# A change to a kernel

A Trainium2 kernel in raw Bass. Each change is traced through the code before it is run; then its result is given, and at the end why.

## The inputs

From the reference program:

~~~python
D_MODEL = 1024
BATCH = 1
SEQ = 512
DEPTH = 2
GRID_W = 64
CTX_LEN = 256
N_EVEN = (DEPTH + 1) // 2
N_ODD = DEPTH // 2
EPS = 1e-6
ROPE_BASE = 10000.0
RET_HEADS = 4
RET_DK = 128
RET_DV = 128
RET_CHUNK = 128
RET_QK = RET_HEADS * RET_DK
RET_VW = RET_HEADS * RET_DV
LRU_WIDTH = 512
LRU_BLOCKS = 8
LRU_BLOCK = LRU_WIDTH // LRU_BLOCKS
LRU_CONV = 4
LRU_C = 8.0
AB_SPLITS = (RET_QK, 2 * RET_QK, 2 * RET_QK + RET_VW, 2 * RET_QK + 2 * RET_VW,
             2 * RET_QK + 2 * RET_VW + LRU_WIDTH)
AB_IN = 2 * RET_QK + 2 * RET_VW + 2 * LRU_WIDTH
AB_MIX = RET_VW + LRU_WIDTH
MLA_HEADS = 16
MLA_NOPE = 64
MLA_ROPE = 32
MLA_V = 64
MLA_Q_RANK = 384
MLA_KV_RANK = 256
MLA_IN = MLA_Q_RANK + MLA_KV_RANK + MLA_ROPE
MLA_Q_BLOCK = 128
MLA_SCALE = (MLA_NOPE + MLA_ROPE) ** -0.5
MOE_GROUPS = 4
MOE_PER_GROUP = 8
MOE_EXPERTS = MOE_GROUPS * MOE_PER_GROUP
MOE_TOPK = 2
MOE_HIDDEN = 512
MOE_BLOCK = 128
kernel_name = 'hybrid_retention_rglru_mla_hmoe_dit'
~~~

The reference program's inputs, by name, type and shape:

~~~text
x: float32 [1, 512, 1024]
c: float32 [1, 1024]
ctx: float32 [1, 256, 1024]
c_ctx: float32 [1024]
ada_w: float32 [2, 1024, 6144]
ada_b: float32 [2, 6144]
norm_g: float32 [2, 2, 1024]
ab_w_in: float32 [1, 1024, 3072]
ab_w_out: float32 [1, 1024, 1024]
ret_decay_logit: float32 [1, 2, 4]
lru_conv_w: float32 [1, 4, 512]
lru_conv_b: float32 [1, 512]
lru_gate_w: float32 [1, 2, 2, 8, 64, 64]
lru_gate_b: float32 [1, 2, 2, 512]
lru_lambda: float32 [1, 2, 512]
mla_w_in: float32 [1, 1024, 672]
mla_q_norm_g: float32 [1, 384]
mla_kv_norm_g: float32 [1, 256]
mla_w_uq: float32 [1, 384, 1536]
mla_w_ukv: float32 [1, 256, 2048]
mla_w_out: float32 [1, 1024, 1024]
moe_group_w: float32 [2, 1024, 4]
moe_group_b: float32 [2, 4]
moe_expert_w: float32 [2, 1024, 32]
moe_expert_b: float32 [2, 32]
moe_w_gate: float32 [2, 32, 1024, 512]
moe_w_up: float32 [2, 32, 1024, 512]
moe_w_down: float32 [2, 32, 512, 1024]
final_norm_g: float32 [1024]
~~~

## The kernel

This version passes the check below. Parts that the changes do not touch are left out, as marked.

~~~python
import math
from contextlib import ExitStack
import numpy as np
import concourse.bass as bass
from concourse import mybir
F32 = mybir.dt.float32
I32 = mybir.dt.int32
ALU = mybir.AluOpType
ACT = mybir.ActivationFunctionType
AX = mybir.AxisListType.X
P = 128
DM = 1024
SEQ = 512
CTX = 256
TOK = CTX + SEQ
DEPTH = 2
KD = DM // P
CT = CTX // P
NT = TOK // P
# ... lines 20 to 22 left out
RH, RD = 4, 128
LW = 512
LT = LW // P
# ... lines 26 to 29 left out
AH, NOPE, ROPE, VD = 16, 64, 32, 64
QR, KVR = 384, 256
MLA_SCALE = (NOPE + ROPE) ** -0.5
G, EPG = 4, 8
E = G * EPG
HID = 512
HT_N = HID // P
CAP = P
ROUTES = G + E
BLOCKS = E + 2 * NT - 1
class Chain:
    def __init__(self, eng, sem, base=0):
        self.eng, self.sem, self.n = eng, sem, base
# ... lines 43 to 57 left out
    def sb(self, name, shape, dt=F32):
        return self.stack.enter_context(self.nc.sbuf_tensor(f"{self.tag}_{name}", shape, dt))
    def ps(self, name, shape, dt=F32):
        return self.stack.enter_context(self.nc.psum_tensor(f"{self.tag}_{name}", shape, dt))
    def sem(self, name):
        self.sems.append(self.nc.alloc_semaphore(f"{self.tag}_{name}"))
        return self.sems[-1]
# ... lines 65 to 67 left out
    V = nc.vector
# ... lines 69 to 88 left out
def carve(space):
    used = [0]
    def piece(_name, shape):
        size = math.prod(shape[1:])
        part = space[:, used[0]:used[0] + size]
        used[0] += size
        if len(shape) == 3:
            return part.rearrange("p (a b) -> p a b", a=shape[1])
        if len(shape) == 4:
            return part.rearrange("p (a b c) -> p a b c", a=shape[1], b=shape[2])
        return part
    return piece
class RowNorm:
# ... lines 102 to 110 left out
    def square(self, act, t):
# ... lines 112 to 115 left out
        nc.scalar.activation(self.junk[:], self.c.X[:, self.t0 + t, :], ACT.Square,
                             accum_out=self.ms[:, col]).then_inc(self.sq_done, 1)
        act.wait_ge(self.sq_done, t + 1)
        nc.scalar.activation(self.root[:, col], self.ms[:, col], ACT.Sqrt, scale=1.0 / DM,
                             bias=self.eps[:]).then_inc(self.root_done, 1)
# ... lines 121 to 124 left out
class NormModulate(RowNorm):
    def __init__(self, nc, c, a, s, layer, sub, t0, x_ready, h_out=None, sb=None, hT_free=None,
                 pairs=1, logits=None):
        sb = sb or s.sb
# ... lines 129 to 135 left out
        self.tp = [s.ps(f"ntp{i}", [P, 4, P]) for i in range(2 * pairs)]
# ... lines 137 to 141 left out
        self.m_ready, self.m_done, self.scaled, self.h_done, self.tr_done, self.ev_act, self.ev_dve = (
            s.sem(n) for n in ("norm_m_ready", "norm_m_done", "norm_scaled", "norm_h_done", "norm_tr_done", "norm_ev_act", "norm_ev_dve"))
# ... lines 144 to 161 left out
    def logits(self, pe, t):
# ... lines 163 to 185 left out
        V = self.nc.vector
# ... lines 187 to 194 left out
    def scale(self, dve, link, t):
        self.inverse(dve, link, t)
        st = 1 if self.t0 + t < CT else 0
        if t >= self.HB:
            dve.wait_ge(self.tr_done, 2 * (t - self.HB) + 2)
            if self.h_out is not None:
                dve.wait_ge(self.h_stored[t % self.HB], 16 * (t // self.HB))
        self.nc.vector.scalar_tensor_tensor(out=self.h[:, t % self.HB, :], in0=self.c.X[:, self.t0 + t, :],
                                            scalar=self.rstd[:, t:t + 1], in1=self.mb[:, st, 1, :],
                                            op0=ALU.mult, op1=ALU.mult).then_inc(self.scaled, 1)
# ... lines 205 to 211 left out
    def transpose(self, pe, t):
        pe.wait_ge(self.h_done, t + 1)
        for half in range(2):
            if t >= self.pairs:
                pe.wait_ge(self.ev_dve if half else self.ev_act, t - self.pairs + 1)
            for j in range(4):
                k = 4 * half + j
                last = self.nc.tensor.transpose(self.bank(t, half)[:, j, :], self.h[:, t % self.HB, k * P:(k + 1) * P],
                                                self.c.ident[:])
            last.then_inc(self.tr_done, 1)
    def first_half(self, act, t):
# ... lines 223 to 225 left out
        self.nc.scalar.copy(self.c.hT[:, 0:4, t * P:(t + 1) * P], self.bank(t, 0)[:]).then_inc(self.ev_act, 1)
    def second_half(self, eng, t, copy=None):
        if t == 0 and self.hT_free:
            self.hT_free(eng)
        eng.wait_ge(self.tr_done, 2 * t + 2)
        (copy or self.nc.vector.tensor_copy)(self.c.hT[:, 4:8, t * P:(t + 1) * P], self.bank(t, 1)[:]).then_inc(self.ev_dve, 1)
# ... lines 232 to 242 left out
def load_rows(eng, c, a, ready):
    for t in range(NT):
        rows = a["ctx"][0, t * P:(t + 1) * P, :] if t < CT else a["x"][0, (t - CT) * P:(t - CT + 1) * P, :]
        eng.dma_start(c.X[:, t, :], rows).then_inc(ready[t], 16)
def ab_project(nc, c, a, k, hT, rows, u, yT, space):
    with Scope(nc, "abp") as s:
        S = 2
# ... lines 250 to 255 left out
        RI = s.sb("ri", [P, 4 * TOK])
        R, I = ([RI[:, (2 * n + i) * TOK:(2 * n + i + 1) * TOK] for i in range(2)] for n in range(2))
# ... lines 258 to 278 left out
        bias0, bias = gt[:, 0:512], s.sb("bias", [P, 512])
# ... lines 280 to 282 left out
        scale, shift = s.sb("scale", [P, 2, KD]), s.sb("shift", [P, 2, KD])
        eps = s.sb("eps", [P, 1])
        ms, root, rstd, tmp = (s.sb(n, [P, NT]) for n in ("ms", "root", "rstd", "tmp"))
        ps = [s.ps(f"ps{i}", [P, 512]) for i in range(RB)]
# ... lines 287 to 314 left out
        UNITS = [(d, ct) for d in range(2) for ct in range(LT)]
# ... lines 316 to 328 left out
        def load_bias(eng, r, buf, ready):
            l, cols = ada_columns(r)
            for st in range(2):
                eng.dma_start(bias_rows(buf, st), a["ada_b"][l, cols].rearrange("(j n) -> j n", n=512)).then_inc(ready, 16)
        @block.sync
        def _(sp):
# ... lines 335 to 344 left out
            def clear_slots(b):
                lo = 0 if b >= E else P // 4
                sp.dma_start(c.ys[b * P + lo:(b + 1) * P, :].rearrange("p (a n) -> p a n", a=4),
                             zero[lo:, None, :].to_broadcast([P - lo, 4, DM // 4])).then_inc(z_stored, 16)
# ... lines 349 to 362 left out
            sp.wait_ge(scaled, NT)
# ... lines 364 to 366 left out
            for dg in range(4):
                for half in range(2):
                    src = a["lru_gate_w"][0, dg // 2, dg % 2].rearrange("(c b) i j -> b i c j", b=2)
                    sp.dma_start(gw[half * LB:(half + 1) * LB, dg, :, half * LB:(half + 1) * LB],
                                 src[half]).then_inc(gw_ready, 16)
            sp.wait_ge(z_set, 1)
            for i in range(len(groups)):
# ... lines 374 to 378 left out
                for n in range(len(ADA_AT)):
                    if ADA_AT[n] == i:
# ... lines 381 to 384 left out
                        if n % KD == KD - 1:
# ... lines 386 to 388 left out
                            for st in range(2):
                                sp.dma_start(c.mods[st, l, cols].rearrange("(j n) -> j n", n=512),
                                             bias_rows(bias, st)).then_inc(stored, 16)
# ... lines 392 to 398 left out
        def _(pool):
# ... lines 400 to 402 left out
            nc.gpsimd.memset(bias[:], 0.0).then_inc(zeroed, 1)
# ... lines 404 to 432 left out
        def _(pe):
# ... lines 434 to 438 left out
            def x_transposes(t):
                pe.wait_ge(scaled, t + 1)
                for half in range(2):
                    if t >= 2:
                        pe.wait_ge(tr_dve if half else tr_act, t - 1)
# ... lines 444 to 447 left out
                    last.then_inc(tr, 1)
# ... lines 449 to 461 left out
            for i, (b, what) in enumerate(groups):
# ... lines 463 to 477 left out
                last.then_inc(mm, 1)
                if last_of_block(i):
                    pe.wait_ge(mm, i + 1)
# ... lines 481 to 500 left out
        def _(act):
# ... lines 502 to 512 left out
            for lo in (0, NT // 2):
                for t in range(lo, lo + NT // 2):
                    act.wait_ge(x_in[t], 16)
                    nc.scalar.activation(junk, c.X[:, t, :], ACT.Square, accum_out=ms[:, t:t + 1]).then_inc(sq, 1)
                    act.wait_ge(sq, t + 1)
                nc.scalar.activation(root[:, lo:lo + NT // 2], ms[:, lo:lo + NT // 2], ACT.Sqrt, scale=1.0 / DM,
                                     bias=eps[:]).then_inc(root_done, 1)
            for t in range(NT):
                act.wait_ge(tr, 2 * t + 1)
# ... lines 522 to 526 left out
            for st, (o, m) in ((1, PARTS[0]), (0, PARTS[1])):
                for kk in range(1, KD, 2):
                    nc.scalar.activation(hT[:, kk, o:o + m], hT[:, kk, o:o + m], ACT.Identity,
                                         scale=scale[:, st, kk:kk + 1], bias=shift[:, st, kk:kk + 1]).then_inc(aff_act, 1)
            act.wait_ge(cleared, 1)
            for i in range(C):
# ... lines 533 to 536 left out
                act.wait_ge(mm, i + 1)
                channels_out(nc.scalar.copy, i).then_inc(ev_act, 1)
            act.wait_ge(p_ready, 16 * (CONV + 5))
            act.wait_ge(n4_done, 1)
            def row_groups(lo, hi):
                for i in range(C + lo, C + hi):
                    b, t = groups[i]
                    act.wait_ge(mm, i + 1)
                    if b == 1:
                        nc.scalar.mul(rows[:, b, t, :], ps[i % RB][:], RD ** -0.5).then_inc(ev_act, 1)
                    else:
                        nc.scalar.copy(rows[:, b, t, :], ps[i % RB][:]).then_inc(ev_act, 1)
            for j, (d, ct) in enumerate(UNITS):
# ... lines 550 to 553 left out
                for g in range(2):
                    for e, (o, m) in enumerate(PARTS):
                        nc.scalar.activation((R, I)[g][j % 2][:, o:o + m], gps[g][e], ACT.Sigmoid,
                                             bias=gb[:, 2 * d + g, ct:ct + 1]).then_inc(sig, 1)
                act.wait_ge(sig, 4 * j + 2)
                nc.scalar.activation(R[j % 2], R[j % 2], ACT.Tanh, scale=n4[:, d * LT + ct:d * LT + ct + 1]).then_inc(th, 1)
                if j < LT:
                    act.wait_ge(y_in, j + 1)
                    nc.scalar.activation(gt[:], gt[:], ACT.Tanh, scale=math.sqrt(2.0 / math.pi)).then_inc(y_out, 1)
# ... lines 563 to 566 left out
        def _(dve):
# ... lines 568 to 570 left out
            def ada_out(r):
                dve.wait_ge(b_ready, 32 * r)
                dve.wait_ge(ring_used, KD * r)
                V.tensor_add(bias[:], aps[:], bias[:]).then_inc(mod_done, 1)
            V.memset(eps[:], EPS).then_inc(eps_set, 1)
            for n, lo in enumerate((0, NT // 2)):
# ... lines 577 to 579 left out
                for t in range(lo, lo + NT // 2):
                    if t >= 2:
                        dve.wait_ge(tr, 2 * (t - 2) + 2)
                    V.tensor_scalar(xn[t % 2], c.X[:, t, :], rstd[:, t:t + 1], None, ALU.mult).then_inc(scaled, 1)
                    if t >= 1:
                        dve.wait_ge(tr, 2 * (t - 1) + 2)
                        V.tensor_copy(hT[:, 4:8, (t - 1) * P:t * P],
                                      ps[2 * ((t - 1) % 2) + 1][:].rearrange("p (n m) -> p n m", m=P)).then_inc(tr_dve, 1)
            dve.wait_ge(tr, 2 * NT)
# ... lines 589 to 625 left out
            for j, (d, ct) in enumerate(UNITS):
# ... lines 627 to 640 left out
                if d == 0:
                    V.tensor_tensor_scan(hs[:, ct, 0:TOK], r_, i_, 0.0, ALU.mult, ALU.add).then_inc(unit_done, 1)
# ... lines 643 to 645 left out
                V.tensor_tensor_scan(xc[:, TOK - 1:CTX - 1:-1], r_[:, TOK - 1:CTX - 1:-1],
                                     i_[:, TOK - 1:CTX - 1:-1], xc[:, 0:1], ALU.mult, ALU.add).then_inc(unit_done, 1)
# ... lines 648 to 654 left out
def small_tables(nc, a, k, s, take, dm):
# ... lines 656 to 660 left out
    ready, io, e_in, e_out, chain, lg_ready, xi_done, dm_done, dcols = (
        s.sem(n) for n in ("ready", "io", "e_in", "e_out", "tchain", "lg_ready", "xi_done", "dm_done", "dcols"))
# ... lines 663 to 688 left out
        V = nc.vector
# ... lines 690 to 706 left out
        link(V.scalar_tensor_tensor(out=k.sp[:], in0=acc[:], scalar=2.0, in1=z[:], op0=ALU.mult, op1=ALU.add))
# ... lines 708 to 715 left out
    def scalar(act):
        act.wait_ge(e_in, 1)
        nc.scalar.activation(e[:], az[:], ACT.Exp).then_inc(e_out, 1)
        act.wait_ge(dcols, 1)
        nc.scalar.activation(k.zeta[:], k.zeta[:], ACT.Exp).then_inc(xi_done, 1)
        nc.scalar.activation(k.dec[:], k.dec[:], ACT.Exp).then_inc(xi_done, 1)
        for d in range(2):
            for h in range(RH):
                lg = k.lg[:, d * RH + h:d * RH + h + 1]
                nc.scalar.activation(k.XI[:, d, h, :], jrow[:, d, :], ACT.Exp, scale=lg).then_inc(xi_done, 1)
                nc.scalar.activation(dm[:, d, h, :], dist[:, d, :], ACT.Exp, scale=lg).then_inc(dm_done, 1)
    return Bodies(sync, early, gpsimd, vector, scalar, tables_done)
def retention(nc, c, a, k, rows, qT, kT, w, w_ready, gate, gate_ready, ms):
    ORDER = (list(range(NT)), list(range(CT))[::-1] + list(range(CT, NT))[::-1])
    with Scope(nc, "ret") as s:
# ... lines 731 to 738 left out
        (trq, trk, evq, evk, vz_done, u_done, st_done, sc, sc_ev, o_done, o_ev, qx_done,
         chain, squared, tail) = (s.sem(n) for n in (
# ... lines 741 to 763 left out
        def _(pe):
            def transposes(t):
                for x, ps, ev, tr in ((q_t, tq, evq, trq), (k_t, tk, evk, trk)):
                    if t >= 1:
                        pe.wait_ge(ev, t)
                    for h in range(RH):
                        last = nc.tensor.transpose(ps[:, h, :], x[:, t, h * RD:(h + 1) * RD], c.ident[:])
                    last.then_inc(tr, 1)
# ... lines 772 to 786 left out
            def scores(t):
                if t >= 2:
                    pe.wait_ge(sc_ev, t - 1)
                for h in range(RH):
                    last = nc.tensor.matmul(sp_[t % 2][:, h, :], kT[:, h, t * P:(t + 1) * P],
                                            qT[:, h, t * P:(t + 1) * P], start=True, stop=True)
                last.then_inc(sc, 1)
            scores(0)
            for t in range(NT):
# ... lines 796 to 806 left out
                last.then_inc(o_done, 1)
        @block.scalar
        def _(act):
            for t in range(NT):
                act.wait_ge(trq, t + 1)
                nc.scalar.copy(qT[:, :, t * P:(t + 1) * P], tq[:]).then_inc(evq, 1)
                act.wait_ge(trk, t + 1)
                nc.scalar.copy(kT[:, :, t * P:(t + 1) * P], tk[:]).then_inc(evk, 1)
            nc.scalar.activation(rows[:, 3], rows[:, 3], ACT.Silu).then_inc(tail, 1)
            for t in range(NT):
                act.wait_ge(o_done, t + 1)
                nc.scalar.copy(rows[:, 0, t, :].rearrange("p (h e) -> p h e", h=RH), op[t % 2][:]).then_inc(o_ev, 1)
        @block.vector
        def _(dve):
            link = Chain(dve, chain)
            V = nc.vector
            def sum_squares(t):
                dve.wait_ge(squared, t + 1)
                V.tensor_reduce(ms[:, t * RH:(t + 1) * RH], rows[:, 1, t].rearrange("p (h e) -> p h e", e=RD),
                                AX, ALU.add).then_inc(tail, 1)
# ... lines 827 to 838 left out
            for t in range(NT):
                if t >= 2:
                    dve.wait_ge(o_done, t - 1)
                for d in range(2):
                    V.tensor_tensor(qx[t % 2][d][:], qT[:, :, t * P:(t + 1) * P], k.XI[:, d], ALU.mult).then_inc(qx_done, 1)
                dve.wait_ge(sc, t + 1)
# ... lines 845 to 849 left out
def ab_output(nc, c, a, gate, rows, yT, w, w_ready, ms):
    with Scope(nc, "abo") as s:
# ... lines 852 to 855 left out
        tp = [s.ps(f"tp{i}", [P, RH, P]) for i in range(2)]
        ps = [s.ps(f"ps{i}", [P, 512]) for i in range(4)]
        chain, root_done, r_done, tr, tr_ev, mm, x_done = (
            s.sem(n) for n in ("chain", "root_done", "r_done", "tr", "tr_ev", "mm", "x_done"))
        logits = tp[0][:].rearrange("p h n -> p (h n)")[:, 0:NT * ROUTES].rearrange("p (t n) -> p t n", t=NT)
        norm = NormModulate(nc, c, a, s, 0, 1, 0, lambda eng, t: eng.wait_ge(x_done, 2 * t + 2), c.h_rows,
                            logits=logits)
# ... lines 863 to 870 left out
        def _(act):
            act.wait_ge(norm.eps_set, 1)
            nc.scalar.activation(root[:], ms[:], ACT.Sqrt, scale=1.0 / RD, bias=norm.eps[:]).then_inc(root_done, 1)
            for t in range(NT):
                act.wait_ge(tr, t + 1)
                nc.scalar.copy(rT[:, :, t * P:(t + 1) * P], tp[t % 2][:]).then_inc(tr_ev, 1)
# ... lines 877 to 909 left out
        def _(pe):
            for t in range(NT):
# ... lines 912 to 916 left out
                last.then_inc(tr, 1)
            pe.wait_ge(w_ready, 16)
            for t in range(NT):
                pe.wait_ge(tr_ev, t + 1)
                for half in range(2):
                    n = 2 * t + half
                    if n >= 4:
                        pe.wait_ge(x_done, n - 3)
# ... lines 925 to 928 left out
                    last.then_inc(mm, 1)
# ... lines 930 to 938 left out
def add_gated(nc, dve, link, c, gate, t, t0, ps, tmp, mm, x_done):
    st = 1 if t0 + t < CT else 0
    for half in range(2):
        n = 2 * t + half
        cols = slice(half * 512, (half + 1) * 512)
        dve.wait_ge(mm, n + 1)
        link(nc.vector.tensor_tensor(tmp[n % 2][:], ps[n % len(ps)][:], gate[:, st, cols], ALU.mult))
        nc.vector.tensor_tensor(c.X[:, t0 + t, cols], c.X[:, t0 + t, cols], tmp[n % 2][:], ALU.add).then_inc(x_done, 1)
# ... lines 947 to 950 left out
def ab_layer(nc, c, a, k):
    with Scope(nc, "ab") as s:
        rows = s.sb("rows", [P, 4, NT, QK])
        yT = s.sb("yT", [P, LT, TOK])
        space = s.sb("w", [P, KD * DM])
# ... lines 956 to 966 left out
def mla_latents(nc, c, a, hT, k):
    IN = QR + KVR + ROPE
    L = NT - CT
    with Scope(nc, "mlat") as s:
# ... lines 971 to 981 left out
        ps = [s.ps(f"ps{i}", [P, 2, 512]) for i in range(2)]
        tq, tk, tr_ = (s.ps(n, [P, 4, P]) for n in ("tq", "tk", "tr"))
        g_ready, mm, ev, sq, root_done, chain, rows_done, qtr, ktr, rtr, q_ev, k_ev, r_ev, set_ = (
            s.sem(n) for n in ("g_ready", "mm", "ev", "sq", "root_done", "chain", "rows_done", "qtr",
# ... lines 986 to 997 left out
        def _(pe):
            pe.wait_ge(k.w_in_ready, 16)
            for t in range(NT):
                if t >= 2:
                    pe.wait_ge(ev, t - 1)
# ... lines 1003 to 1009 left out
                last.then_inc(mm, 1)
            for t in range(NT):
# ... lines 1012 to 1025 left out
                nc.tensor.transpose(tr_[0:ROPE, 0, :], p[:, t, QR + KVR:], c.ident[:]).then_inc(rtr, 1)
        @block.scalar
        def _(act):
            act.wait_ge(set_, 1)
            n = 0
            for t in range(NT):
                act.wait_ge(ev, t + 1)
                for i, (o, m) in enumerate(((0, QR), (QR, KVR))):
# ... lines 1034 to 1036 left out
                    nc.scalar.activation(junk[:, 0:m], p[:, t, o:o + m], ACT.Square, accum_out=ms[:, i, t:t + 1]).then_inc(sq, 1)
                    act.wait_ge(sq, n)
            nc.scalar.activation(root[:, 0], ms[:, 0], ACT.Sqrt, scale=1.0 / QR, bias=eps[:]).then_inc(root_done, 1)
            nc.scalar.activation(root[:, 1], ms[:, 1], ACT.Sqrt, scale=1.0 / KVR, bias=eps[:]).then_inc(root_done, 1)
        @block.vector
        def _(dve):
# ... lines 1043 to 1048 left out
            for t in range(NT):
                dve.wait_ge(mm, t + 1)
                if t >= CT:
                    link(V.tensor_copy(p[:, t, 0:QR], ps[t % 2][:, 0, 0:QR]))
                V.tensor_copy(p[:, t, QR:], ps[t % 2][:, 1, 0:KVR + ROPE]).then_inc(ev, 1)
            dve.wait_ge(g_ready, 48)
            x1, x2 = (p[:, CT:, QR + KVR + i * (ROPE // 2):QR + KVR + (i + 1) * (ROPE // 2)] for i in range(2))
            dve.wait_ge(ev, NT)
# ... lines 1057 to 1075 left out
            for t in range(NT):
                if t >= CT:
                    dve.wait_ge(qtr, t - CT + 1)
                    V.tensor_tensor(k.cqT[:, :, (t - CT) * P:(t - CT + 1) * P], tq[:, 0:QR // P, :],
                                    g[:, 0:QR // P, None].to_broadcast([P, QR // P, P]), ALU.mult).then_inc(q_ev, 1)
                dve.wait_ge(ktr, t + 1)
                V.tensor_tensor(k.ckT[:, :, t * P:(t + 1) * P], tk[:, 0:KVR // P, :],
# ... lines 1083 to 1085 left out
def mla_heads(nc, c, a, k):
    L = NT - CT
    QD = NOPE + ROPE
    HALF = TOK // 2
    with Scope(nc, "mhead") as s:
        wq, wkv = k.wq, k.wkv
        q = k.q
        cs = s.sb("cs", [P, 2, L, ROPE // 2])
        ta, tb = (s.sb(n, [P, AH, ROPE // 2]) for n in ("ta", "tb"))
        ps = [s.ps(f"ps{i}", [P, 512]) for i in range(8)]
        cs_ready, mm, chain, rot, kr_done = (s.sem(n) for n in ("cs_ready", "mm", "chain", "rot", "kr_done"))
# ... lines 1097 to 1099 left out
        groups += [("q", t, b) for t in range(L) for b in range(3)]
        groups += [("k", h, b) for h in range(0, AH, 2) for b in range(2)]
        groups += [("t", h, 0) for h in range(AH)]
        Q_END = NT * 2 + L * 3
        def copy_out(eng_copy, eng_scale, i, kind, x, b):
# ... lines 1105 to 1109 left out
            if kind == "k":
                return [eng_copy(k.KT[0:NOPE, x + j, b * HALF:(b + 1) * HALF], bank[64 * j:64 * j + NOPE, 0:HALF])
                        for j in range(2)]
            return [eng_scale(k.QT[0:QD, x, :], bank[0:QD, :])]
# ... lines 1114 to 1117 left out
        def _(pool):
            for h in range(1, AH):
                nc.gpsimd.tensor_copy(k.KT[NOPE:NOPE + ROPE, h, :], k.KT[NOPE:NOPE + ROPE, 0, :]).then_inc(kr_done, 1)
            pool.wait_ge(kr_done, AH - 1)
        @block.tensor
        def _(pe):
            pe.wait_ge(k.heads_ready, 32)
            wv = wkv[:].rearrange("p k (h two n) -> p k h two n", two=2, n=VD)
            for i, (kind, x, b) in enumerate(groups):
# ... lines 1127 to 1129 left out
                if kind == "v":
                    for j in range(KVR // P):
                        last = nc.tensor.matmul(bank[:], k.ckT[:, j, x * P:(x + 1) * P], wv[:, j, b * 8:(b + 1) * 8, 1, :],
                                                start=(j == 0), stop=(j == KVR // P - 1))
                elif kind == "q":
                    for j in range(QR // P):
                        last = nc.tensor.matmul(bank[:], k.cqT[:, j, x * P:(x + 1) * P], wq[:, j, b * 512:(b + 1) * 512],
                                                start=(j == 0), stop=(j == QR // P - 1))
                elif kind == "k":
                    for j in range(KVR // P):
                        for e in range(2):
                            last = nc.tensor.matmul(bank[64 * e:64 * e + NOPE, 0:HALF], wv[:, j, x + e, 0, :],
                                                    k.ckT[:, j, b * HALF:(b + 1) * HALF],
                                                    start=(j == 0), stop=(j == KVR // P - 1))
                else:
                    pe.wait_ge(rot, L)
                    for t in range(L):
                        last = nc.tensor.transpose(bank[0:QD, t * P:(t + 1) * P], q[:, t, x * QD:(x + 1) * QD], c.ident[:])
                last.then_inc(mm, 1)
        @block.scalar
        def _(act):
            for i in range(0, len(groups), 2):
                act.wait_ge(mm, i + 1)
                copies = copy_out(nc.scalar.copy, lambda o, x: nc.scalar.mul(o, x, MLA_SCALE), i, *groups[i])
                copies[-1].then_inc(evs[0], 1)
        @block.vector
        def _(dve):
            link = Chain(dve, chain)
            V = nc.vector
            dve.wait_ge(cs_ready, 16)
            for i in range(1, len(groups), 2):
                dve.wait_ge(mm, i + 1)
                copies = copy_out(V.tensor_copy, lambda o, x: V.tensor_scalar(o, x, MLA_SCALE, None, ALU.mult),
                                  i, *groups[i])
                copies[-1].then_inc(evs[1], 1)
                if i + 1 == Q_END:
                    dve.wait_ge(evs[0], Q_END // 2)
                    dve.wait_ge(evs[1], Q_END // 2)
                    for t in range(L):
                        x = q[:, t, :].rearrange("p (h n) -> p h n", n=QD)
                        x1, x2 = x[:, :, NOPE:NOPE + ROPE // 2], x[:, :, NOPE + ROPE // 2:]
                        co, si = (cs[:, j, t, None, :].to_broadcast([P, AH, ROPE // 2]) for j in range(2))
                        link(V.tensor_tensor(ta[:], x1, si, ALU.mult))
                        link(V.tensor_tensor(tb[:], x2, si, ALU.mult))
                        link(V.tensor_tensor(x1, x1, co, ALU.mult))
                        link(V.tensor_tensor(x2, x2, co, ALU.mult))
                        link(V.tensor_tensor(x1, x1, tb[:], ALU.subtract))
                        V.tensor_tensor(x2, x2, ta[:], ALU.add).then_inc(rot, 1)
                        dve.wait_ge(rot, t + 1)
# ... lines 1179 to 1199 stand in the diff
            load_gates(sp, c, k.gate, k.gate_ready, 1, 0, 1)
            sp.wait_ge(k.gate_ready, 16)
        @block.tensor
# ... lines 1203 to 1292 stand in the diff
            norm.load(sp)
            norm.load_router(sp)
# ... lines 1295 to 1312 stand in the diff
                    last = nc.tensor.matmul(ps[n % 4][:], oT[:, j, t * P:(t + 1) * P], w[:, j, half * 512:(half + 1) * 512],
                                            start=(j == 0), stop=(j == KD - 1))
# ... lines 1315 to 1322 stand in the diff
            norm.transpose(pe, L - 1)
# ... lines 1324 to 1333 stand in the diff
                    norm.first_half(act, t - 1)
            norm.first_half(act, L - 1)
        @block.vector
        def _(dve):
            link = Chain(dve, chain)
            norm.prepare(dve)
            for t in range(L):
                if t >= 1:
                    norm.scale(dve, link, t - 1)
                add_gated(nc, dve, link, c, k.gate, t, CT, ps, tmp, mm, x_done)
                if t >= 1:
                    norm.second_half(dve, t - 1)
            norm.scale(dve, link, L - 1)
            norm.second_half(dve, L - 1)
            norm.logits_out(dve)
        @block.gpsimd
        def _(pool):
            for t in range(L):
                norm.shift(pool, t)
def mla_buffers(s):
    k = Box()
    k.KT = s.sb("KT", [P, AH, TOK])
    k.cqT = s.sb("cqT", [P, QR // P, SEQ])
    k.ckT = s.sb("ckT", [P, KVR // P, TOK])
    k.V = s.sb("V", [P, NT, AH * VD])
    IN = QR + KVR + ROPE
    k.w_in = k.V[:].rearrange("p t n -> p (t n)")[:, 0:KD * IN].rearrange("p (k n) -> p k n", k=KD)
    k.w_in_ready = s.sem("w_in_ready")
    return k
def load_w_in(sp, a, k):
    sp.dma_start(k.w_in, a["mla_w_in"][0].rearrange("(k p) n -> p k n", p=P)).then_inc(k.w_in_ready, 16)
def mla_layer(nc, c, a, k):
    L = NT - CT
    with Scope(nc, "mlak") as s:
# ... lines 1368 to 1374 stand in the diff
            k.wkv = s1.sb("wkv", [P, KVR // P, AH * (NOPE + VD)])
            mla_latents(nc, c, a, c.hT, k)
            mla_heads(nc, c, a, k)
        with Scope(nc, "mlawo") as s1:
            k.wo = s1.sb("wo", [P, KD, DM])
            attention(nc, c, a, k)
            mla_output(nc, c, a, k)
def routing(nc, c, a, layer, t0, r, prefetch):
    T = NT - t0
    OVB = T * 2 - 1
    STEPS = T - 1
    NB = E + OVB
    with Scope(nc, f"route{layer}") as s:
        take = carve(c.hT[:].rearrange("p k n -> p (k n)"))
        g4 = [take("g4", [P, T, G]) for i in range(2)]
        t1 = [take("t1", [P, T, 1]) for i in range(5)]
        e8 = [take("e8", [P, T, EPG]) for i in range(5)]
        sel = take("sel", [P, T, G, EPG])
        pick = take("pick", [P, 2, T * E])
        both = take("both", [P, T, E])
        pos, nb, hot, block_of = (take(n, [P, T, E]) for n in ("pos", "nb", "hot", "block_of"))
        chosen = take("chosen", [P, 2, T * E])
        row, blk = (take(n, [P, 2 * T]) for n in ("row", "blk"))
# ... lines 1398 to 1408 left out
        io_ready, m_done, pos_done, chain, hots_done, list_done = (
            s.sem(n) for n in ("io_ready", "m_done", "pos_done", "chain", "hots_done", "list_done"))
# ... lines 1411 to 1438 left out
        def _(dve):
            link = Chain(dve, chain)
# ... lines 1441 to 1443 left out
            def first_hot(out, vals, top, order, tmp, best, n):
                link(V.tensor_reduce(top[:, :, 0], vals, AX, ALU.max))
                link(V.tensor_tensor(tmp, vals, top.to_broadcast([P, T, n]), ALU.is_equal))
                link(V.tensor_tensor(tmp, tmp, order[:, None, :].to_broadcast([P, T, n]), ALU.mult))
                link(V.tensor_reduce(best[:, :, 0], tmp, AX, ALU.max))
# ... lines 1449 to 1453 left out
            link(V.tensor_reduce(e8[0], sel.rearrange("p t g e -> p t e g"), AX, ALU.add))
# ... lines 1455 to 1464 left out
            link(V.tensor_reduce(cnt, cps[:].rearrange("p t e -> p e t"), AX, ALU.add))
# ... lines 1466 to 1483 left out
            for of, into in ((pos, row), (block_of, blk)):
                flat = of.rearrange("p t e -> p (t e)")
                link(V.tensor_tensor(chosen, pick, flat[:, None, :].to_broadcast([P, 2, T * E]), ALU.mult))
# ... lines 1487 to 1491 left out
            for k in range(2):
                half = blk_hot[:, k * T:(k + 1) * T, :]
# ... lines 1494 to 1522 left out
def experts(nc, c, a, layer, t0, r, w):
    with Scope(nc, f"exp{layer}") as s:
        S = len(w.g)
# ... lines 1526 to 1536 left out
        hT = take("hT", [P, HT_N, P])
# ... lines 1538 to 1673 left out
        def _(act):
# ... lines 1675 to 1678 left out
            def x_copy(n, q):
                act.wait_ge(xtr, n + 1)
                nc.scalar.copy(xT[:, 0:4, :], xps[0][:]).then_inc(xt_act, 1)
            def turn(n, q, i, more=True):
# ... lines 1683 to 1691 left out
                def rows_out(rows):
                    act.wait_ge(d_used, n + 1)
                    act.wait_ge(y_free[q], i * 16 + 16)
                    if rows == Q:
                        nc.scalar.copy(y[q][0:Q, 0:HC], yps[0][0:Q, 0:HC])
                        nc.scalar.copy(y[q][0:Q, HC:2 * HC], yps[0][Q:2 * Q, 0:HC]).then_inc(y_act, 1)
                    else:
                        nc.scalar.copy(y[q][0:rows, 0:512], yps[0][0:rows, :]).then_inc(y_act, 1)
# ... lines 1700 to 1715 left out
        def _(dve):
# ... lines 1717 to 1724 left out
            def turn(n, q, i, more=True):
# ... lines 1726 to 1735 left out
                def rows_out(rows):
# ... lines 1737 to 1741 left out
                    else:
                        nc.vector.tensor_copy(hT[:, :, 0:rows], hps[:, :, 0:rows]).then_inc(ht_done, 1)
# ... lines 1744 to 1760 left out
def further_blocks(nc, c, a, layer, t0, r):
    T = NT - t0
    OVB = T * 2 - 1
    with Scope(nc, f"more{layer}") as s:
# ... lines 1765 to 1771 left out
        hT = s.sb("hT", [P, HT_N, P])
# ... lines 1773 to 1849 left out
        def _(dve):
            num = asked(dve)
            with dve.If(num > 0):
                with dve.Fori(0, OVB) as b:
                    with dve.If(b < num):
# ... lines 1855 to 1859 left out
                        nc.vector.tensor_copy(hT[:], hps[:]).then_inc(ht, 1)
                        dve.wait_ge(down, b + 1)
                        nc.vector.tensor_copy(y[:], yps[:]).then_inc(y_done, 1)
def combine(nc, c, a, layer, t0, r, prefetch=None):
    T = NT - t0
    with Scope(nc, f"comb{layer}") as s:
# ... lines 1866 to 1868 left out
        weighed, x_done, chain = s.sem("weighed"), s.sem("x_done"), s.sem("chain")
        gate = s.sb("gate", [P, 1 if t0 else 2, DM])
        gate_ready = s.sem("gate_ready")
        gs, ex = s.sb("gs", [P, T]), s.sb("ex", [P, T])
        exp_done, w_done = s.sem("exp_done"), s.sem("w_done")
        tile_done = lambda eng, t: eng.wait_ge(x_done, t + 1)
# ... lines 1875 to 1888 left out
        def _(pool):
            for t in range(T + 1):
                if t < T:
                    if t >= YB:
                        pool.wait_ge(x_done, t - YB + 1)
# ... lines 1894 to 1902 left out
        def _(act):
            nc.scalar.activation(r.gshift[:, 0:T, :], r.gshift[:, 0:T, :], ACT.Exp).then_inc(exp_done, 1)
            nc.scalar.activation(ex[:], r.eshift[:, 0:T], ACT.Exp).then_inc(exp_done, 1)
# ... lines 1906 to 1916 left out
        def _(dve):
# ... lines 1918 to 1923 left out
            V.tensor_tensor(r.w[:, 1, 0:T], r.w[:, 0, 0:T], ex[:], ALU.mult).then_inc(w_done, 1)
            dve.wait_ge(w_done, 1)
            dve.wait_ge(gate_ready, 16 if t0 else 32)
            for t in range(T + 2):
                if t < T:
# ... lines 1929 to 1934 left out
                    V.tensor_tensor(c.X[:, t0 + t, :], c.X[:, t0 + t, :], y0[:], ALU.add).then_inc(x_done, 1)
# ... lines 1936 to 1965 left out
class FinalNorm(RowNorm):
    def __init__(self, nc, c, a, s, t0, x_ready):
        super().__init__(nc, c, a, s, t0, x_ready, s.sb)
        self.o = s.sb("o", [P, self.T, DM])
        self.o_done, self.stored = s.sem("o_done"), s.sem("stored")
# ... lines 1971 to 1973 left out
    def store(self, sp):
        for t in range(self.T):
            sp.wait_ge(self.o_done, t + 1)
# ... lines 1977 to 1981 left out
    def scale(self, dve, link, t):
        self.inverse(dve, link, t)
        self.nc.vector.scalar_tensor_tensor(out=self.o[:, t, :], in0=self.c.X[:, self.t0 + t, :],
                                            scalar=self.rstd[:, t:t + 1], in1=self.g[:],
                                            op0=ALU.mult, op1=ALU.mult).then_inc(self.o_done, 1)
# ... lines 1987 to 1999 left out
        c.X = s.sb("X", [P, NT, DM])
        c.hT = s.sb("hT", [P, KD, TOK])
        c.lg = s.sb("lg", [P, NT, ROUTES])
        c.ident, c.ones, c.before = (s.sb(n, [P, P]) for n in ("ident", "ones", "before"))
# ... lines 2004 to 2035 left out
        both = np.stack([np.cos(ang), np.sin(ang)]).astype(np.float32)
# ... lines 2037 to 2053 left out
~~~

## The check

Each version is built for the chip and then run in the instruction-level simulator with its race detector on. The run must end, and the outputs must be finite and agree with the reference within bounds. A version can fail by a data race, a semaphore race, a deadlock, NaN or inf, wrong values, a read of memory that it has not written, or a refusal by the build. The simulator fills memory that was never written with NaN and refuses most reads of bytes that still belong to an earlier tile. The race detector takes semaphore waits and drains, with what follows from them, as order. Queue order serves between TensorE's matmuls and transposes, except in the row-tile case below; on another engine it does not order a compute instruction's write after an earlier compute instruction's read, whatever the distance. It also counts as data races, when nothing orders them, two engines on one PSUM bank and 32-partition quadrant, reads included; two matmuls from different row tiles of one tiling mode into one bank and quadrant; and two Pool instructions in which different Q7 cores both read or both write the same 16 partitions, the cores being counted from each operand's start partition. A wait on an engine's compute instruction covers its earlier compute instructions. Most reads of SBUF or PSUM bytes last written under another tensor's name are refused, padding included.

## Change 1, to the kernel above

~~~diff
--- before.py
+++ after.py
@@ -1179,21 +1179,29 @@
 def attention(nc, c, a, k):
     L = NT - CT
     QD = NOPE + ROPE
-    UNITS = [(h, t) for h in range(AH) for t in range(L)]
-    N = len(UNITS)
+    GROUPS = [(j, half) for j in range(AH // 2) for half in range(2)]
+    UNITS = [(2 * j + e, 2 * half + t) for j, half in GROUPS for e in range(2) for t in range(2)]
+    N, M = len(UNITS), len(GROUPS)
+    R = 3
+    QN = 2 * P
+    KEYS = (1, 2, 2, 1)
     with Scope(nc, "att") as s:
-        pr = [k.cqT[:].rearrange("p a b -> p (a b)")[:, i * TOK:(i + 1) * TOK] for i in range(2)]
-        pT = [k.ckT[:, i, :].rearrange("p (n m) -> p n m", m=P) for i in range(2)]
-        nmax = s.sb("nmax", [P, 2])
-        tot = s.sb("tot", [P, 2])
-        inv = s.sb("inv", [P, 2])
-        sc = [s.ps(f"sc{i}", [P, 2, 512]) for i in range(2)]
+        space = [k.cqT[:].rearrange("p a b -> p (a b)"), k.ckT[:].rearrange("p a b -> p (a b)")]
+        pr = [space[i // 2][:, (i % 2) * TOK:(i % 2 + 1) * TOK] for i in range(R)]
+        flat = c.hT[:].rearrange("p k n -> p (k n)")
+        pT = [flat[:, i * 2 * NT * QN:(i + 1) * 2 * NT * QN].rearrange("p (e k q) -> p e k q", e=2, k=NT) for i in range(2)]
+        nmax, tot, inv = (s.sb(n, [P, R]) for n in ("nmax", "tot", "inv"))
+        banks = s.ps("sc", [P, 5 * 512])
+        sc = [banks[:, i * TOK:(i + 1) * TOK] for i in range(R)]
+        CUT = [512, 256, 512]
         tp = [s.ps(f"tp{i}", [P, 3, P]) for i in range(2)]
-        pv = [s.ps(f"pv{i}", [P, 512]) for i in range(2)]
-        sc_done, mx, ex, tr, ev_a, ev_d, pv_done, inv_done, o_done = (
-            s.sem(n) for n in ("sc_done", "mx", "ex", "tr", "ev_a", "ev_d", "pv_done", "inv_done", "o_done"))
+        pv = s.ps("pv", [P, 2, QN])
+        sc_done, mx, ex, inv_done, scaled, tr, ev_a, ev_d, pv_done, o_done = (
+            s.sem(n) for n in ("sc_done", "mx", "ex", "inv_done", "scaled", "tr", "ev_a", "ev_d", "pv_done", "o_done"))
         block = s.block()
-        HALF = TOK // 2
+        def place(n):
+            h, t = UNITS[n]
+            return pT[n // 4 % 2][:, h % 2, :, (t % 2) * P:(t % 2 + 1) * P]
         @block.sync
         def _(sp):
             sp.dma_start(k.wo[:], a["mla_w_out"][0].rearrange("(k p) n -> p k n", p=P)).then_inc(k.wo_ready, 16)
@@ -1203,90 +1211,106 @@
         def _(pe):
             def scores(n):
                 h, t = UNITS[n]
-                if n >= 2:
-                    pe.wait_ge(ex, n - 1)
-                for b in range(2):
-                    last = nc.tensor.matmul(sc[n % 2][:, b, 0:HALF], k.QT[0:QD, h, t * P:(t + 1) * P],
-                                            k.KT[0:QD, h, b * HALF:(b + 1) * HALF], start=True, stop=True)
+                if n >= R:
+                    pe.wait_ge(ex, n - R + 1)
+                cut = CUT[n % R]
+                for lo, hi in ((0, cut), (cut, TOK)):
+                    last = nc.tensor.matmul(sc[n % R][:, lo:hi], k.QT[0:QD, h, t * P:(t + 1) * P],
+                                            k.KT[0:QD, h, lo:hi], start=True, stop=True)
                 last.then_inc(sc_done, 1)
-            def values(n):
-                h, t = UNITS[n]
-                if n >= 2:
-                    pe.wait_ge(o_done, n - 1)
-                for kt in range(NT):
-                    if kt % 3 == 0:
-                        pe.wait_ge((ev_a, ev_d)[kt // 3], n + 1)
-                    last = nc.tensor.matmul(pv[n % 2][:, 0:VD], pT[n % 2][:, kt, :], k.V[:, kt, h * VD:(h + 1) * VD],
-                                            start=(kt == 0), stop=(kt == NT - 1))
-                last.then_inc(pv_done, 1)
+            def values(g, lo, hi):
+                j, half = GROUPS[g]
+                if lo == 0:
+                    pe.wait_ge(ev_a, 4 * g + 4)
+                    pe.wait_ge(ev_d, 4 * g + 4)
+                    if g >= 2:
+                        pe.wait_ge(o_done, g - 1)
+                for kt in range(lo, hi):
+                    for e in range(2):
+                        h = 2 * j + e
+                        last = nc.tensor.matmul(pv[VD * e:VD * (e + 1), g % 2, :], k.V[:, kt, h * VD:(h + 1) * VD],
+                                                pT[g % 2][:, e, kt, :], start=(kt == 0), stop=(kt == NT - 1))
+                if hi == NT:
+                    last.then_inc(pv_done, 1)
             scores(0)
+            scores(1)
             for n in range(N):
-                if n + 1 < N:
-                    scores(n + 1)
-                pe.wait_ge(ex, n + 1)
+                if n + 2 < N:
+                    scores(n + 2)
+                pe.wait_ge(scaled, n + 1)
                 for b, ev in ((0, ev_a), (1, ev_d)):
                     if n >= 1:
                         pe.wait_ge(ev, n)
-                    for j in range(3):
-                        kt = 3 * b + j
-                        last = nc.tensor.transpose(tp[b][:, j, :], pr[n % 2][:, kt * P:(kt + 1) * P], c.ident[:])
+                    for i in range(3):
+                        kt = 3 * b + i
+                        last = nc.tensor.transpose(tp[b][:, i, :], pr[n % R][:, kt * P:(kt + 1) * P], c.ident[:])
                     last.then_inc(tr, 1)
-                if n >= 1:
-                    values(n - 1)
-            values(N - 1)
+                if n >= 4:
+                    u = n % 4
+                    values(n // 4 - 1, sum(KEYS[:u]), sum(KEYS[:u + 1]))
+            values(M - 1, 0, NT)
         @block.scalar
         def _(act):
+            def evict(n):
+                if n >= 8 and n % 4 == 0:
+                    act.wait_ge(pv_done, n // 4 - 1)
+                act.wait_ge(tr, 2 * n + 1)
+                nc.scalar.copy(place(n)[:, 0:3, :], tp[0][:]).then_inc(ev_a, 1)
+            def output(g):
+                j, half = GROUPS[g]
+                act.wait_ge(pv_done, g + 1)
+                nc.scalar.copy(k.QT[:, j, half * QN:(half + 1) * QN], pv[:, g % 2, :]).then_inc(o_done, 1)
             for n in range(N):
                 act.wait_ge(mx, n + 1)
-                if n >= 2:
-                    act.wait_ge(inv_done, n - 1)
-                nc.scalar.activation(pr[n % 2].rearrange("p (b m) -> p b m", b=2), sc[n % 2][:, :, 0:HALF], ACT.Exp,
-                                     bias=nmax[:, n % 2:n % 2 + 1], accum_out=tot[:, n % 2:n % 2 + 1]).then_inc(ex, 1)
-                if n >= 2:
-                    act.wait_ge(pv_done, n - 1)
-                act.wait_ge(tr, 2 * n + 1)
-                nc.scalar.copy(pT[n % 2][:, 0:3, :], tp[0][:]).then_inc(ev_a, 1)
+                if n >= R:
+                    act.wait_ge(tr, 2 * (n - R) + 2)
+                nc.scalar.activation(pr[n % R], sc[n % R], ACT.Exp, bias=nmax[:, n % R:n % R + 1],
+                                     accum_out=tot[:, n % R:n % R + 1]).then_inc(ex, 1)
+                if n >= 1:
+                    evict(n - 1)
+                if n >= 8 and n % 4 == 1:
+                    output(n // 4 - 2)
+            evict(N - 1)
+            output(M - 2)
+            output(M - 1)
         @block.vector
         def _(dve):
+            V = nc.vector
             def maximum(n):
                 dve.wait_ge(sc_done, n + 1)
-                if n >= 2:
-                    dve.wait_ge(ex, n - 1)
-                nc.vector.tensor_reduce(nmax[:, n % 2:n % 2 + 1], sc[n % 2][:, :, 0:HALF], mybir.AxisListType.XY,
-                                        ALU.max, negate=True).then_inc(mx, 1)
-            def output(n):
-                h, t = UNITS[n]
+                if n >= R:
+                    dve.wait_ge(ex, n - R + 1)
+                V.tensor_reduce(nmax[:, n % R:n % R + 1], sc[n % R], AX, ALU.max, negate=True).then_inc(mx, 1)
+            def scale(n):
+                i = slice(n % R, n % R + 1)
+                dve.wait_ge(ex, n + 1)
+                V.reciprocal(inv[:, i], tot[:, i]).then_inc(inv_done, 1)
                 dve.wait_ge(inv_done, n + 1)
-                dve.wait_ge(pv_done, n + 1)
-                nc.vector.tensor_scalar(k.O[:, t, h * VD:(h + 1) * VD], pv[n % 2][:, 0:VD], inv[:, n % 2:n % 2 + 1],
-                                        None, ALU.mult).then_inc(o_done, 1)
+                V.tensor_scalar(pr[n % R], pr[n % R], inv[:, i], None, ALU.mult).then_inc(scaled, 1)
+            def evict(n):
+                if n >= 8 and n % 4 == 0:
+                    dve.wait_ge(pv_done, n // 4 - 1)
+                dve.wait_ge(tr, 2 * n + 2)
+                V.tensor_copy(place(n)[:, 3:6, :], tp[1][:]).then_inc(ev_d, 1)
             maximum(0)
             for n in range(N):
                 if n + 1 < N:
                     maximum(n + 1)
-                if n >= 2:
-                    dve.wait_ge(pv_done, n - 1)
-                dve.wait_ge(tr, 2 * n + 2)
-                nc.vector.tensor_copy(pT[n % 2][:, 3:6, :], tp[1][:]).then_inc(ev_d, 1)
+                scale(n)
                 if n >= 1:
-                    output(n - 1)
-                if n >= 2:
-                    dve.wait_ge(o_done, n - 1)
-                nc.vector.reciprocal(inv[:, n % 2:n % 2 + 1], tot[:, n % 2:n % 2 + 1]).then_inc(inv_done, 1)
-            output(N - 1)
+                    evict(n - 1)
+            evict(N - 1)
 def mla_output(nc, c, a, k):
     L = NT - CT
     with Scope(nc, "mlao") as s:
-        w, O = k.wo, k.O
+        w = k.wo
         oT = k.QT[:, 0:KD, :]
         tmp = [s.sb(f"tmp{i}", [P, 512]) for i in range(2)]
-        tp = [s.ps(f"tp{i}", [P, 4, P]) for i in range(2)]
         ps = [s.ps(f"ps{i}", [P, 512]) for i in range(4)]
-        tr, ev, mm, x_done, chain = (s.sem(n) for n in ("tr", "ev", "mm", "x_done", "chain"))
-        logits = tp[0][:].rearrange("p h n -> p (h n)")[:, 0:L * ROUTES].rearrange("p (t n) -> p t n", t=L)
+        mm, x_done, chain = (s.sem(n) for n in ("mm", "x_done", "chain"))
+        logits = s.ps("logits", [P, L, ROUTES])[:]
         norm = NormModulate(nc, c, a, s, 1, 1, CT, lambda eng, t: eng.wait_ge(x_done, 2 * t + 2), c.h_rows,
-                            carve(k.KT[:].rearrange("p h n -> p (h n)")), lambda eng: eng.wait_ge(tr, 2 * L),
-                            logits=logits)
+                            carve(k.KT[:].rearrange("p h n -> p (h n)")), logits=logits)
         block = s.block()
         @block.sync
         def _(sp):
@@ -1295,18 +1319,9 @@
             norm.store(sp)
         @block.tensor
         def _(pe):
-            for n in range(2 * L):
-                t, half = divmod(n, 2)
-                if n >= 2:
-                    pe.wait_ge(ev, n - 1)
-                for j in range(4):
-                    m = 4 * half + j
-                    last = nc.tensor.transpose(tp[n % 2][:, j, :], O[:, t, m * P:(m + 1) * P], c.ident[:])
-                last.then_inc(tr, 1)
             pe.wait_ge(k.wo_ready, 16)
             for n in range(2 * L):
                 t, half = divmod(n, 2)
-                pe.wait_ge(ev, 2 * t + 2)
                 if n >= 4:
                     pe.wait_ge(x_done, n - 3)
                 for j in range(KD):
@@ -1315,8 +1330,6 @@
                 last.then_inc(mm, 1)
                 if half and t >= 1:
                     norm.transpose(pe, t - 1)
-                if half and t == 2:
-                    pe.wait_ge(ev, 2 * L)
                 if half and t >= 2:
                     norm.logits(pe, t - 2)
             norm.logits(pe, L - 2)
@@ -1324,10 +1337,6 @@
             norm.logits(pe, L - 1)
         @block.scalar
         def _(act):
-            for n in range(2 * L):
-                t, half = divmod(n, 2)
-                act.wait_ge(tr, n + 1)
-                nc.scalar.copy(oT[:, 4 * half:4 * half + 4, t * P:(t + 1) * P], tp[n % 2][:]).then_inc(ev, 1)
             for t in range(L):
                 norm.square(act, t)
                 if t >= 1:
@@ -1368,7 +1377,6 @@
         k.gate = s.sb("gate", [P, 1, DM])
         k.gate_ready, k.heads_ready, k.wo_ready = (s.sem(n) for n in ("gate_ready", "heads_ready", "wo_ready"))
         k.q = c.hT[:].rearrange("p k n -> p (k n)").rearrange("p (t n) -> p t n", t=L)
-        k.O = k.q[:, :, 0:AH * VD]
         k.QT = s.sb("QT", [P, AH, L * P])
         with Scope(nc, "mlaw") as s1:
             k.wq = s1.sb("wq", [P, QR // P, AH * (NOPE + ROPE)])
~~~

### Trace

1. The diff, hunk by hunk.
- Units are regrouped: `GROUPS` has 16 entries, `UNITS` 64, `R = 3`, `QN = 256`.
- SBUF: `pr` has three slots in `k.cqT` and `k.ckT`; `pT` has two in `c.hT`; `nmax, tot, inv` have three columns.
- PSUM: one `banks` tensor of 2560 fp32 holds three `sc` slots of 768; `tp` has two tiles; `pv` is one [P, 2, 256] tensor.
- Semaphores: `scaled` is new, and `o_done` now counts groups.
- TensorE: scores split at `CUT`, values transposed into 64-partition halves and spread by `KEYS`.
- ScalarE: exp, evict, output into `k.QT`. VectorE: maximum, scale in place, evict.
- `mla_output`: the O transposes with `tr`/`ev` go, `logits` gets its own PSUM tensor, and `k.O` goes.

2. Units. `UNITS[n]` is (2j+e, 2·half+t). Units 0 to 3 are (0,0), (0,1), (1,0), (1,1), which is group 0 (j=0, half=0). Group 1 is (0,2), (0,3), (1,2), (1,3). `place(n)` takes `n // 4 % 2`, `h % 2`, `t % 2`, so each unit has its own quarter. N is 64 and M is 16.

3. SBUF sizes. One `pT` slot is 2·6·256 = 3072 elements, and two are 6144 = 8·768, exactly `c.hT`. `cqT` is 3·512 = 1536, which holds two `pr` slots of 768; `ckT` is 2·768 and holds the third. All fit.

4. PSUM banks, 512 fp32 each. `sc[0]` is 0:768: bank 0 and the lower half of bank 1. `sc[1]` is 768:1536: the upper half of bank 1 and bank 2. `sc[2]` is 1536:2304: bank 3 and half of bank 4. With `CUT = [512, 256, 512]`, the matmuls write 0:512, 512:768; 768:1024, 1024:1536; 1536:2048, 2048:2304. None crosses a bank, and each has at most 512 columns. Five banks, two for `tp` and one for `pv` (2·256·4 = 2048 bytes) make eight, so there is room. Slots 0 and 1 share bank 1, though.

5. Question: is anything ordering the users of bank 1? TensorE runs `scores(0)`, then `scores(1)`. The guard `if n >= R: pe.wait_ge(ex, n - R + 1)` is skipped for both. `scores(0)` ends with `last.then_inc(sc_done, 1)`, making it 1. VectorE's `maximum(0)` waits `sc_done` ≥ 1 and reads `sc[0]`, 0:768, all partitions. Meanwhile `scores(1)` writes 768:1024 of the same bank on all four quadrants. No wait stands between that matmul and `maximum(0)`: TensorE waits for nothing, and VectorE waits only for the first unit. The columns are disjoint, but the Trainium skill's PSUM page says a different address in the same bank and quadrant still collides, and the check counts it as a data race. The finding holds from the first trip.

6. Further trips of the same fault. `maximum(1)` waits `sc_done` ≥ 2 and reads `sc[1]`, bank 1. ScalarE's exp for unit 0 waits `mx` ≥ 1 and reads `sc[0]`, bank 1. VectorE issues `maximum(1)` before `scale(0)`, whose `ex` wait comes later, so the two reads are unordered. Reads against reads count too. Middle trip: `scores(3)` waits `ex` ≥ 1 and writes `sc[0]` in bank 1, while exp for unit 1 still reads `sc[1]` there; waiting for unit 0's exp does not cover unit 1's.

7. `pv`: both `g % 2` halves lie in one bank. `values(g)` waits `o_done` ≥ g − 1, that is output(g − 2). Output(g − 1) reads `pv[:, (g-1) % 2, :]` after `pv_done` ≥ g, at ScalarE trip n = 4g + 5. TensorE runs `values(g)` at trips 4g + 4 to 4g + 7. For g = 1, `values(1)` starts at n = 8 with no `o_done` wait, and output(0) comes at ScalarE n = 9. Nothing orders all of those matmuls against that copy. This is a second bank conflict, met later.

8. Are the `pv` sums right apart from that? For each kt, e = 0 writes partitions 0:64 and e = 1 writes 64:128, so `start` clears separate quadrants. Group g's accumulation ends before group g + 1 starts, so clearing the whole bank costs no unfinished sum. K is 128 on both, so no row tiles are involved. `sum(KEYS)` is 6 and covers 0:1, 1:3, 3:5, 5:6. This closes.

9. Does a wait cycle exist? At trip n TensorE's `scores(n + 2)` needs `ex` ≥ n (for n ≥ 1), then `scaled` ≥ n + 1 and both `ev` ≥ n. ScalarE's exp(n) needs `tr` ≥ 2n − 4, then evict(n − 1) needs `tr` ≥ 2n − 1, both from earlier TensorE trips. At n = 8 evict needs `pv_done` ≥ 1; `values(0)` finishes at TensorE n = 7. Output(g) at ScalarE n = 4g + 9 needs `pv_done` ≥ g + 1, from TensorE trip 4g + 7. At the end evict(63) precedes outputs 14 and 15, and `values(15)` needs `o_done` ≥ 14, from output(13) at n = 61. No cycle.

10. Slot reuse on SBUF. `reciprocal` for n overwrites `inv` column n % 3, read by the scaling of n − 3. `scale(n)` waits `ex` ≥ n + 1; exp(n) waited `tr` ≥ 2(n − 3) + 2; those transposes waited `scaled` ≥ n − 2. Ordered. The same chain covers `tot` and `pr`. `nmax` is held by `dve.wait_ge(ex, n - R + 1)`. The in-place multiply reads `pr` after `ex`, and `inv` after `inv_done`.

11. Output into `k.QT`. Group g writes head g // 2, its half of the columns. Group 0 writes head 0, 0:256, read only by units 0 and 1; group 1 writes 256:512, read by units 4 and 5; group 2 writes head 1, 0:256, read by units 2 and 3. All were scored before the `pv_done` that output waits on. Heads 0 to 7 come out whole on 128 partitions, which is what `oT` reads.

12. `mla_output`: the `ev` waits go with the transposes they guarded; `norm` takes no `hT_free`, and nothing else there uses the removed `tp`. PSUM is four `ps`, one `logits` and two norm tiles, seven banks. The left-out parts of `NormModulate` do not bear on the verdict.

13. Weighing. Nothing points to a build refusal, and no deadlock was found. The bank 1 conflict between `scores(1)` and `maximum(0)` lacks ordering on every schedule and is met first; the bank 1 conflicts of step 6 and the `pv` conflict follow. The forecast is a data race over a PSUM bank.

Verdict before the run: it fails with a data race (chance of passing: 3 in 100).

### Result

The version failed with a data race.

~~~text
PsumBankConflict: PSUM bank conflict (core 0): DVE READ(att_sc) and the earlier PE WRITE(att_sc) both use PSUM bank 1, partitions 0-31, and nothing orders them: the earlier instruction is PE instruction #2816 and engine DVE is only synchronized with PE instructions through #2815.
Prior Instruction I-6465 :  PE Matmult out=[dt.float32@att_sc_set+768:[[2560, 128], [1, 256]]] in=[dt.float32@mla_KT_set:[[12288, 96], [1, 256]], dt.float32@mlak_QT_set+128:[[8192, 96], [1, 128]]] start_tensor_calc=True stop_tensor_calc=True tile_size=(128, 128) tile_position=(0, 0) 
Current Instruction I-7832 : DVE TensorReduce wait:S[att_sc_done]>=1 out=[dt.float32@att_nmax_set:[[3, 128], [1, 1]]] in=[dt.float32@att_sc_set:[[2560, 128], [1, 768]]] op=AluOpType.max axis=AxisListType.X negate=True  update:S[att_mx]++1
~~~

## Trying a fix

Step 5 found this fault: PE #2816 is the `scores(1)` matmul at offset 768, while DVE's read of 0:768 waits `att_sc_done` for 1 and covers PE through #2815. Steps 6 and 7 give the other conflicts. Scores and `pv` need slots on whole banks.

~~~diff
--- before.py
+++ after.py
@@ -1192,9 +1192,7 @@
         pT = [flat[:, i * 2 * NT * QN:(i + 1) * 2 * NT * QN].rearrange("p (e k q) -> p e k q", e=2, k=NT) for i in range(2)]
         nmax, tot, inv = (s.sb(n, [P, R]) for n in ("nmax", "tot", "inv"))
-        banks = s.ps("sc", [P, 5 * 512])
-        sc = [banks[:, i * TOK:(i + 1) * TOK] for i in range(R)]
-        CUT = [512, 256, 512]
+        sc = [s.ps(f"sc{i}", [P, 2 * 512])[:, 0:TOK] for i in range(2)]
         tp = [s.ps(f"tp{i}", [P, 3, P]) for i in range(2)]
-        pv = s.ps("pv", [P, 2, QN])
+        pv = s.ps("pv", [P, 2, 512])
         sc_done, mx, ex, inv_done, scaled, tr, ev_a, ev_d, pv_done, o_done = (
             s.sem(n) for n in ("sc_done", "mx", "ex", "inv_done", "scaled", "tr", "ev_a", "ev_d", "pv_done", "o_done"))
@@ -1212,9 +1210,8 @@
             def scores(n):
                 h, t = UNITS[n]
-                if n >= R:
-                    pe.wait_ge(ex, n - R + 1)
-                cut = CUT[n % R]
-                for lo, hi in ((0, cut), (cut, TOK)):
-                    last = nc.tensor.matmul(sc[n % R][:, lo:hi], k.QT[0:QD, h, t * P:(t + 1) * P],
+                if n >= 2:
+                    pe.wait_ge(ex, n - 1)
+                for lo, hi in ((0, 512), (512, TOK)):
+                    last = nc.tensor.matmul(sc[n % 2][:, lo:hi], k.QT[0:QD, h, t * P:(t + 1) * P],
                                             k.KT[0:QD, h, lo:hi], start=True, stop=True)
                 last.then_inc(sc_done, 1)
@@ -1229,5 +1226,5 @@
                     for e in range(2):
                         h = 2 * j + e
-                        last = nc.tensor.matmul(pv[VD * e:VD * (e + 1), g % 2, :], k.V[:, kt, h * VD:(h + 1) * VD],
+                        last = nc.tensor.matmul(pv[VD * e:VD * (e + 1), g % 2, 0:QN], k.V[:, kt, h * VD:(h + 1) * VD],
                                                 pT[g % 2][:, e, kt, :], start=(kt == 0), stop=(kt == NT - 1))
                 if hi == NT:
@@ -1260,10 +1257,10 @@
                 j, half = GROUPS[g]
                 act.wait_ge(pv_done, g + 1)
-                nc.scalar.copy(k.QT[:, j, half * QN:(half + 1) * QN], pv[:, g % 2, :]).then_inc(o_done, 1)
+                nc.scalar.copy(k.QT[:, j, half * QN:(half + 1) * QN], pv[:, g % 2, 0:QN]).then_inc(o_done, 1)
             for n in range(N):
                 act.wait_ge(mx, n + 1)
                 if n >= R:
                     act.wait_ge(tr, 2 * (n - R) + 2)
-                nc.scalar.activation(pr[n % R], sc[n % R], ACT.Exp, bias=nmax[:, n % R:n % R + 1],
+                nc.scalar.activation(pr[n % R], sc[n % 2], ACT.Exp, bias=nmax[:, n % R:n % R + 1],
                                      accum_out=tot[:, n % R:n % R + 1]).then_inc(ex, 1)
                 if n >= 1:
@@ -1281,5 +1278,5 @@
                 if n >= R:
                     dve.wait_ge(ex, n - R + 1)
-                V.tensor_reduce(nmax[:, n % R:n % R + 1], sc[n % R], AX, ALU.max, negate=True).then_inc(mx, 1)
+                V.tensor_reduce(nmax[:, n % R:n % R + 1], sc[n % 2], AX, ALU.max, negate=True).then_inc(mx, 1)
             def scale(n):
                 i = slice(n % R, n % R + 1)
~~~

Each score slot and each `pv` half now owns its banks: 4 + 2 for `tp` + 2 is exactly eight. `scores(n)` waits for exp(n - 2), which followed that unit's maximum. At trip n TensorE needs exp(n), whose inputs come from trips before n, so no cycle appears. `pr` and the statistics keep three slots. The remaining risk is a second fault in `mla_output` or in left-out lines, hidden until now; a pass is likely. Chance of passing: 85 in 100.

The patched version passed the check.

The run confirms that the patched version passes; it was not run on a chip. The patch cures the fault: no bank holds two score slots or both `pv` halves. The `pv` hunks were not tested alone, so step 7's conflict is argued from the code only. Given up is the third PSUM score slot: `scores(n)` now waits for exp(n - 2) instead of exp(n - 3). `pr`, `nmax`, `tot` and `inv` keep three slots.

## Why change 1 failed

The rule goes by bank and 32-partition quadrant, not by columns; the check applies it, and the Trainium skill's PSUM page states it. Before the change, each `sc` slot was a [P, 2, 512] tensor and each `pv` slot a [P, 512] tensor, so no two slots met in a bank. A run on a chip would go wrong if the accesses overlap in time: the page reports that hardware does not stall, raises `PSUM_COLLISION` and mostly gives the reader wrong data.

The trace in hindsight. Step 5 decided it: it named exactly the reported pair. The failing run stopped there, so step 6's further bank 1 conflicts and step 7's `pv` conflict were not shown by it. Recounted, step 7 holds: the pieces of `values(1)` at trips 8 and 9 are unordered with output(0), while those at 10 and 11 come after the wait for `ev_a` at 10, which follows that copy. The patched version lacks this second fault, since each `pv` half has its own bank. Step 12 set aside left-out lines of `NormModulate`; the verdict did not rest on them.

To carry over. When PSUM slots may share a bank, count each slot's first and last fp32 column from a bank boundary and divide by 512. If two slots meet in a bank and in a 32-partition quadrant of it, require an ordering between one engine's use of one slot and another engine's use of the other, reads included, even for disjoint columns. Between TensorE's matmuls and transposes queue order serves, except across row tiles of one tiling mode in one bank and quadrant.
